# A change to a kernel

A Trainium2 kernel in Tile for eight cores. Each change is traced through the code before it is run; then its result is given, and at the end why.

## The inputs

From the reference program:

~~~python
D_MODEL = 1024
BATCH = 1
SEQ = 2048
DEPTH = 2
N_META = 16
BLOCK = 128
N_PAD = BLOCK - N_META
NORM_EPS = 1e-6
NEG = -1e30
SB_HEADS = 8
SB_DIM = 64
SB_WIDTH = SB_HEADS * SB_DIM
MLA_HEADS = 8
MLA_Q_LORA = 256
MLA_KV_LORA = 128
MLA_NOPE = 64
MLA_ROPE = 32
MLA_V = 64
MLA_WIDTH = MLA_HEADS * MLA_V
ROPE_BASE = 10000.0
SWA_HEADS = 16
SWA_KV_HEADS = 2
SWA_DIM = 64
SWA_WINDOW = 128
SWA_WIDTH = SWA_HEADS * SWA_DIM
EVEN_SPLITS = [SB_WIDTH, SB_WIDTH, SB_WIDTH, SB_WIDTH,
               MLA_Q_LORA, MLA_KV_LORA, MLA_ROPE, MLA_WIDTH]
EVEN_IN = sum(EVEN_SPLITS)
EVEN_OUT = SB_WIDTH + MLA_WIDTH
ODD_SPLITS = [SWA_WIDTH, SWA_KV_HEADS * SWA_DIM, SWA_KV_HEADS * SWA_DIM, SWA_WIDTH]
ODD_IN = sum(ODD_SPLITS)
ODD_OUT = SWA_WIDTH
kernel_name = "hybrid_stickbreak_mla_swa_meta"
_drawn_inputs = setup_float32
def setup_float32(seed: int = 0) -> dict:
    key = jax.random.key(0)
    ks = jax.random.split(key, 13)
    ne = (DEPTH + 1) // 2
    no = DEPTH // 2
    f32 = jnp.float32
    def w(k, shape, fan_in):
        return jax.random.normal(k, shape, f32) * (fan_in ** -0.5)
    def gain(k, shape):
        return 1.0 + 0.05 * jax.random.normal(k, shape, f32)
    return {
        "x": jax.random.normal(ks[0], (BATCH, SEQ, D_MODEL), f32),
        "meta": jax.random.normal(ks[1], (N_META, D_MODEL), f32),
        "norm_g": gain(ks[2], (DEPTH, D_MODEL)),
        "final_g": gain(ks[3], (D_MODEL,)),
        "ev_w_in": w(ks[4], (ne, D_MODEL, EVEN_IN), D_MODEL),
        "ev_q_norm_g": gain(ks[5], (ne, MLA_Q_LORA)),
        "ev_kv_norm_g": gain(ks[6], (ne, MLA_KV_LORA)),
        "ev_w_uq": w(ks[7], (ne, MLA_Q_LORA, MLA_HEADS * (MLA_NOPE + MLA_ROPE)), MLA_Q_LORA),
        "ev_w_ukv": w(ks[8], (ne, MLA_KV_LORA, MLA_HEADS * (MLA_NOPE + MLA_V)), MLA_KV_LORA),
        "ev_w_out": w(ks[9], (ne, EVEN_OUT, D_MODEL), EVEN_OUT),
        "od_w_in": w(ks[10], (no, D_MODEL, ODD_IN), D_MODEL),
        "od_sinks": 0.5 * jax.random.normal(ks[11], (no, SWA_HEADS), f32),
        "od_w_out": w(ks[12], (no, ODD_OUT, D_MODEL), ODD_OUT),
    }
def setup_float32(seed=0):
    import zlib
    import numpy as np
    out = dict(_drawn_inputs(seed))
    spreads = {}
    factors = {'meta': 2.861, 'ev_q_norm_g': 8.0, 'ev_kv_norm_g': 8.0, 'od_sinks': 11.127}
    for name, (base, spread) in spreads.items():
        noise = np.random.default_rng([zlib.crc32(name.encode()), seed]).standard_normal(out[name].shape)
        drawn = base * np.exp(spread * noise) if base else spread * noise
        out[name] = __import__('jax').numpy.asarray(drawn.astype(out[name].dtype))
    for name, factor in factors.items():
        out[name] = (out[name] * factor).astype(out[name].dtype)
    return out
def setup_inputs():
    return {k: jnp.asarray(v).astype(jnp.bfloat16) for k, v in setup_float32(0).items()}
~~~

## The kernel

This version passes the check below. Parts that the changes do not touch are left out, as marked.

~~~python
import numpy as np
import concourse.bass as bass
import concourse.tile as tile
from concourse import mybir
BF = mybir.dt.bfloat16
F16 = mybir.dt.float16
F32 = mybir.dt.float32
AF = mybir.ActivationFunctionType
ALU = mybir.AluOpType
AX = mybir.AxisListType
NEG = -30000.0
L = 2064
LP = 2176
EPS = 1e-6
# ... lines 15 to 20 left out
def _tables():
    t = {}
    pos = np.arange(L, dtype=np.float64)
    inv = 10000.0 ** (-np.arange(16, dtype=np.float64) / 16)
# ... lines 25 to 28 left out
    csk = np.zeros((8, 64, 272), np.float32)
# ... lines 30 to 35 left out
    ident = np.eye(128)
# ... lines 37 to 68 left out
def kernel(tc, ins, outs):
    from contextlib import ExitStack
    with ExitStack() as stack:
        _body(stack, tc, ins, outs)
def _body(stack, tc, ins, outs):
    nc = tc.nc
    pid = nc.partition_id()
    T = {k: nc.inline_tensor(v, name="tb_" + k) for k, v in _tables().items()}
    out = outs[0]
# ... lines 78 to 91 stand in the diff
    spp = SPP.__enter__()
    XP = tc.sbuf_pool(name="xpool", bufs=1)
    xp = XP.__enter__()
    xT = xp.tile([128, 8, L], BF, name="xT")
# ... lines 96 to 99 left out
    gcol = P.tile([128, 16], BF, name="gcol")
    S.dma_start(out=gcol[:], in_=ins["norm_g"][:, :].rearrange("l (k p) -> p (l k)", p=128))
    w5b = xp.tile([128, 8, 320], BF, name="w5b")
    win = ins["ev_w_in"][0].rearrange("(k p) n -> p k n", p=128)
    for i, off in enumerate((0, 512, 1024, 1536, 2464)):
        S.dma_start(out=w5b[:, :, i * 64 : (i + 1) * 64], in_=win[:, :, ds(pid * 64 + off, 64)])
    cst = P.tile([128, 1172], F16, name="cst")
    G.dma_start(out=cst[:], in_=T["cst"][:, :])
    ident, mts, ntri, mb, ones = cst[:, 0:128], cst[:, 128:256], cst[:, 256:384], cst[:, 384:656], cst[:, 656:784]
    mcur, m01 = cst[:, 784:912], cst[:, 912:1040]
    erep, bm4 = cst[:, 1040:1168], cst[:, 1168:1172]
    wcb = xp.tile([128, 8, 416], BF, name="wcb")
    nc.sync.dma_start(out=wcb[:], in_=win[:, :, 2048:2464])
    qS = P.tile([128, L], F16, name="qS")
# ... lines 114 to 117 left out
    gc = P.tile([128, 3], BF, name="gc")
# ... lines 119 to 124 left out
    qM = P.tile([128, L], F16, name="qM")
    kM = P.tile([128, LP], F16, name="kM")
    vM = P.tile([128, 17, 65], BF, name="vM")
    G.memset(qM[96:128, :], 0.0)
    G.memset(kM[96:128, :], 0.0)
    V.memset(kM[0:96, L:], 0.0)
    G.memset(kM[96:97, :], 1.0)
    G.memset(vM[:, :, 64:65], 1.0)
    V.memset(vM[:, 16, 0:64], 0.0)
    gf = P.tile([128, 16], F32, name="gf")
    V.tensor_copy(gf[:], gcol[:])
# ... lines 136 to 149 stand in the diff
        V.tensor_copy(wc[:, :, 432:448], wc[:, :, 384:400])
        V.tensor_copy(wuq[:, :, 96:112], wuq[:, :, 80:96])
        V.tensor_copy(wuq[:, :, 112:128], wuq[:, :, 64:80])
    vS = P.tile([128, 17, 64], BF, name="vS")
    V.memset(vS[:, 16, :], 0.0)
    gT = P.tile([128, L], F16, name="gT")
    rbc = xp.tile([128, L], F16, name="rbc")
    rtk = xp.tile([128, 17], F32, name="rtk")
    ones1 = ones[:, 0:1]
    def squares(src, n, pool, bufs):
        sq = pool.tile([128, 8, n], BF, name="sq%d" % n, bufs=bufs)
        S.activation(sq[:, 0:4, :], src[:, 0:4, :], AF.Square)
        V.tensor_tensor(sq[:, 4:8, :], src[:, 4:8, :], src[:, 4:8, :], ALU.mult)
        return sq
    def colsum(dst, sq, a, w):
        for k in range(8):
            PE.matmul(dst, sq[:, k, a : a + w], ones1, start=k == 0, stop=k == 7)
    def rsq(ps, rows, ncol, inv, r=None):
        if r is None:
            r = W.tile([128, 16], F32, name="rsq", bufs=4)[:rows, :ncol]
        V.tensor_scalar(r, ps, inv, EPS, ALU.mult, ALU.add)
        G.tensor_tensor(r, r, nph[:rows, :ncol], ALU.pow)
        return r
    def diag(r, tiles):
        d = W.tile([128, 512], F16, name="dg", bufs=2)
# ... lines 175 to 204 stand in the diff
        V.scalar_tensor_tensor(
            vS[:tw, 4 * p : 4 * p + nt, :],
            vp[:tw, 0 : nt * 64].rearrange("p (a d) -> p a d", d=64),
            0.5,
            r.unsqueeze(2).to_broadcast([tw, nt, 64]),
            ALU.mult,
            ALU.mult,
        )
    def qrange(c):
        return (0, 16) if c < 0 else (16 + 512 * c, 512)
    def blocks(c):
        t0, n = qrange(c)
# ... lines 217 to 219 left out
        for j in range(4 * c + 5):
            off = max(0, 128 * j - t0)
            dg = None
            if j >= 4 * c:
                dg = (off, min(512, 128 * j + 128 - t0))
            r.append((j, 128, off, off // 128 * 128, dg))
        return r
    cown = xp.tile([128, 4, 256], F16, name="cown")
    G.memset(cown[:, 3, :], 0.0)
    sp = {}
    for c in range(-1, 4):
        for j, kn, off, p0, dg in blocks(c):
            n = qrange(c)[1]
            sp[c, j] = spp.tile([128, n - p0], F16, name="sp_%d_%d" % (c, j)), p0
            if off > p0:
                G.memset(sp[c, j][0][:, 0 : off - p0], 0.0)
# ... lines 236 to 242 stand in the diff
            s = sp[c, j][0]
            S.activation(s[:kn, off - p0 : n - p0], z[:kn, : n - off], AF.Softplus)
            if dg:
                u0, w = t0 + dg[0] - 128 * j, dg[1] - dg[0]
# ... lines 247 to 340 stand in the diff
        def cs_(a):
            return cmeta[:, a, :] if c < 0 else call[:, r0 : r0 + 4, a, 128 * h : 128 * h + 128]
        def sh(ap):
            return ap if c < 0 else ap.rearrange("p (a f) -> p a f", a=4)
        if c >= 0:
            V.tensor_copy(sh(ckv[:, q0 : q0 + n]), cs_(2))
            V.tensor_copy(sh(kM[64:96, q0 : q0 + n]), call[0:32, r0 : r0 + 4, 3, 128 * h : 128 * h + 128])
# ... lines 348 to 360 stand in the diff
        for i in range(nb):
            PE.matmul(vp[:bn, i * 64 : (i + 1) * 64], ckv[:, 512 * c + 128 * i : 512 * c + 128 * i + bn], wukv[:, 64:128], start=True, stop=True)
        V.tensor_scalar_mul(vM[:bn, 4 * c : 4 * c + nb, 0:64], vp[:bn, 0 : 64 * nb].rearrange("p (a d) -> p a d", d=64), 0.5)
    nm = P.tile([128, 17], F16, name="nm")
    V.memset(nm[:], 0.0)
    def row_maxima(c):
        q0, n = qrange(c)
        tiles = [16] if c < 0 else range(4 * c, 4 * c + 4)
        for i in tiles:
            t0, tn = (0, 16) if i == 16 else (16 + 128 * i, 128)
            ncol = t0 + tn
            pm = W.tile([128, 5], F32, name="pm", bufs=3)
            np_ = 0
            for c0 in range(0, ncol, 512):
                c1 = min(c0 + 512, ncol)
                z = zt()
                lo, hi = max(c0, t0), min(c1, ncol)
                msk = lo < hi
                PE.matmul(z[:tn, : c1 - c0], qM[:, t0 : t0 + tn], kM[:, c0:c1], start=True, stop=not msk)
                if msk:
                    PE.matmul(z[:tn, lo - c0 : hi - c0], ident[:tn, :tn], mts[:tn, lo - t0 : hi - t0], start=False, stop=True)
                V.tensor_reduce(pm[:tn, np_ : np_ + 1], z[:tn, : c1 - c0], axis=AX.X, op=ALU.max)
# ... lines 383 to 398 stand in the diff
    nc.sync.dma_start(out=wo0[0:64], in_=ins["ev_w_out"][0, 0:512].rearrange("(h d) n -> d h n", d=64))
    nc.sync.dma_start(out=wo0[64:128], in_=ins["ev_w_out"][0, 512:1024].rearrange("(h d) n -> d h n", d=64))
    wi1 = L1.tile([128, 8, 2304], BF, name="wi1")
    nc.sync.dma_start(out=wi1[:], in_=ins["od_w_in"][0].rearrange("(k p) n -> p k n", p=128))
    fg = L1.tile([128, 1024], BF, name="fg")
    nc.sync.dma_start(out=fg[:], in_=ins["final_g"][:].unsqueeze(0).to_broadcast([128, 1024]))
    skb = L1.tile([128, 16], BF, name="skb")
    nc.sync.dma_start(out=skb[:], in_=ins["od_sinks"][0:1, :].to_broadcast([128, 16]))
    skf = L1.tile([128, 16], F32, name="skf")
# ... lines 408 to 422 left out
    vmt = L1.tile([16, 2, 65], F16, name="vmt")
    V.memset(vmt[:, :, 64:65], 1.0)
    vm4 = L1.tile([128, 2, 4, 65], F16, name="vm4")
    kvall = L1.tile([128, 17, 256], F16, name="kvall")
    V.memset(kvall[:, 0, :], 0.0)
    wo1 = L1.tile([128, 8, 1024], BF, name="wo1")
    nc.sync.dma_start(out=wo1[:], in_=ins["od_w_out"][0].rearrange("(k p) n -> p k n", p=128))
    ab = [P.tile([128, 8, 144], BF, name="ab0"), P.tile([128, 8, 128], BF, name="ab1")]
    rx = [L1.tile([128, 8, 144], BF, name="rx0"), L1.tile([128, 8, 128], BF, name="rx1")]
    ot, done = {}, {}
    def attend(c, head):
        q0, n = qrange(c)
        nt = max(1, n // 128)
# ... lines 436 to 445 stand in the diff
            u0 = q0 + off - 128 * j
            if head == 0:
                s, sp0 = sp[c, j]
                PE.matmul(z[:kn, :m], kS[:, 128 * j : 128 * j + kn], qS[:, q0 + off : q0 + n], start=True, stop=False)
                PE.matmul(z[:kn, :m], ntri[:kn, :kn], s[:kn, off - sp0 : n - sp0], start=False, stop=True)
            else:
# ... lines 452 to 468 stand in the diff
        if head == 0:
            V.tensor_copy(t[:tw, 0:nt, 0:64], ov)
        else:
# ... lines 472 to 477 stand in the diff
            if c < 0:
                om = W.tile([128, 16], BF, name="om", bufs=1)
                V.tensor_tensor(om[:], tp[:, :16], gT[:, 0:16], ALU.mult)
                V.tensor_copy(ab[0][:, :, 0:16], om[:].unsqueeze(1).to_broadcast([128, 8, 16]))
            else:
                h, r0 = c // 2, 4 * (c % 2)
                V.tensor_tensor(
                    ab[h][:, r0 : r0 + 4, 16 - 16 * h : 144 - 16 * h],
                    tp[:, 0:512].rearrange("p (a f) -> p a f", a=4),
                    gT[:, q0 : q0 + n].rearrange("p (a f) -> p a f", a=4),
# ... lines 488 to 512 stand in the diff
        c0 = 16 - 16 * h
# ... lines 514 to 519 stand in the diff
                for k in range(8):
                    PE.matmul(hp[:, u * 256 : u * 256 + n], wo0[:, k, (m + u) * 128 : (m + u + 1) * 128], rx[h][:, k, :], start=k == 0, stop=k == 7)
# ... lines 522 to 570 stand in the diff
            gp = pt()
            for m in range(4):
                for k in range(8):
                    PE.matmul(gp[:, m * 128 : (m + 1) * 128], wi1[:, k, 1280 + (4 * w + m) * 128 : 1280 + (4 * w + m + 1) * 128], hg[:, k, c0:n], start=k == 0, stop=k == 7)
            gs = L1.tile([128, 4, 128], F16, name="gs", bufs=2)
            V.tensor_tensor(gs[:], gp[:].rearrange("p (a f) -> p a f", a=4), rbb, ALU.mult)
            th = L1.tile([128, 4, 128], F16, name="th", bufs=2)
            S.activation(th[:], gs[:], AF.Tanh, scale=0.5)
            V.scalar_tensor_tensor(gT1[:, 4 * w : 4 * w + 4, :], th[:], 1.0, gs[:], ALU.add, ALU.mult)
        for w in range(2):
            qp = pt()
            for m in range(4):
                for k in range(8):
                    PE.matmul(qp[:, m * 128 : (m + 1) * 128], wi1[:, k, (4 * w + m) * 128 : (4 * w + m + 1) * 128], hg[:, k, c0:n], start=k == 0, stop=k == 7)
            qv = q1[h][0:64, 8 * w : 8 * w + 8, :].rearrange("p (a u) f -> p u a f", u=2)
# ... lines 586 to 603 stand in the diff
                z = zt()
                PE.matmul(z[:, 0:272], q1[h][:, u, :], k1[h][:, g, :], start=True, stop=True)
                om = FP.tile([128, 272], F32, name="omk", bufs=5)
                V.tensor_tensor_reduce(out=om[:], in0=z[:, 0:272], in1=mb, scale=1.0, scalar=-1e30, op0=ALU.add, op1=ALU.max, accum_out=m1[:, e : e + 1])
                oms.append(om)
            sk = skf[:, 4 * w : 4 * w + 4]
            V.tensor_tensor(m1[:, 0:4], m1[:, 0:4], sk, ALU.max)
            V.tensor_scalar_mul(m1[:, 4:8], m1[:, 0:4], -1.0)
            V.tensor_tensor(esk[:], m1[:, 4:8], sk, ALU.add)
# ... lines 613 to 621 stand in the diff
                PE.transpose(tp[:, e * 256 + 128 : e * 256 + 256], pe[:, 144:272, e], identb[:])
# ... lines 623 to 632 stand in the diff
                PE.matmul(oe, pT[:, e * 256 + 128 : e * 256 + 256], v1[h][:, 1, g, :], start=False, stop=False)
                PE.matmul(oe, pT[:, 1024:1152], vm4[:, g, e, :], start=False, stop=True)
            ov = o[:, 0:260].rearrange("p (a d) -> p a d", d=65)
            den = W.tile([128, 4], F32, name="den", bufs=2)
            V.tensor_tensor(den[:], ov[:, :, 64], esk[:], ALU.add)
            V.tensor_scalar_mul(den[:], den[:], 2.0)
# ... lines 639 to 674 stand in the diff
            V.scalar_tensor_tensor(fin[:, w * 512 : (w + 1) * 512], fps[w][:], r[:, 0:1], fg[:, w * 512 : (w + 1) * 512], ALU.mult, ALU.mult)
        ev = FP.tile([128, 8, 1024], BF, name="ev")
        exchange(ev[:], fin[:], "f", repeat="R p f -> S p R f")
# ... lines 678 to 688 stand in the diff
~~~

## The check

Each version is built for the chip and then run in the instruction-level simulator with its race detector on. The run must end, and the outputs must be finite and agree with the reference within bounds. A version can fail by a data race, a semaphore race, a deadlock, NaN or inf, wrong values, a read of memory that it has not written, or a refusal by the build. The simulator fills memory that was never written with NaN and refuses most reads of bytes that still belong to an earlier tile. Tile gives a tile its slot at its first write; tiles of one tag take their slots in the order in which the code first writes them, while other ready work may be reordered; a deadlock over slots is found when the kernel is built.

## Change 1, to the kernel above

~~~diff
--- before.py
+++ after.py
@@ -78,14 +78,14 @@
     ds = bass.ds
     GR = [list(range(8))]
     V, S, G, PE = nc.vector, nc.scalar, nc.gpsimd, nc.tensor
-    stack.enter_context(tc.manual_schedule(engines={mybir.EngineType.Pool}))
+    stack.enter_context(tc.manual_schedule(engines={mybir.EngineType.Pool, mybir.EngineType.PE, mybir.EngineType.DVE, mybir.EngineType.Activation}))
     P = stack.enter_context(tc.sbuf_pool(name="persist", bufs=1))
     W = stack.enter_context(tc.sbuf_pool(name="work", bufs=3))
     PS = stack.enter_context(tc.psum_pool(name="ps", bufs=2))
     def zt(dt=F32):
         return PS.tile([128, 512], dt, name="z", bufs=4)
-    def at():
-        return PS.tile([128, 512], F32, name="acc", bufs=2)
+    def at(i):
+        return PS.tile([128, 512], F32, name="acc%d" % i, bufs=1)
     def pt(dt=F32):
         return PS.tile([128, 512], dt, name="pj", bufs=2)
     SPP = tc.sbuf_pool(name="spp", bufs=1, side="right")
@@ -136,14 +136,17 @@
     identb = P.tile([128, 128], BF, name="identb")
     V.tensor_copy(identb[:], ident)
     gcf = P.tile([128, 3], F32, name="gcf")
-    V.tensor_copy(gcf[:], gc[:])
     nph = P.tile([128, 16], F32, name="nph")
     V.memset(nph[:], -0.5)
     w5 = xp.tile([128, 8, 320], F16, name="w5")
-    for k in range(8):
-        V.tensor_scalar_mul(w5[:, k, :], w5b[:, k, :], gf[:, k : k + 1])
+    def scale_w5():
+        for k in range(5):
+            V.tensor_scalar_mul(w5[:, k, :], w5b[:, k, :], gf[:, k : k + 1])
+        for k in range(5, 8):
+            S.mul(w5[:, k, :], w5b[:, k, :], gf[:, k : k + 1])
     wc = xp.tile([128, 8, 448], F16, name="wc")
     def scale_wc():
+        V.tensor_copy(gcf[:], gc[:])
         for k in range(8):
             V.tensor_scalar_mul(wc[:, k, 0:416], wcb[:, k, :], gf[:, k : k + 1])
         V.tensor_copy(wc[:, :, 416:432], wc[:, :, 400:416])
@@ -175,30 +178,40 @@
         for i, (c0, n) in enumerate(tiles):
             V.tensor_scalar_mul(d[:, c0 : c0 + n], ident[:, :n], r[:, i : i + 1])
         return d
-    def project(p):
-        c0, n = 512 * p, min(512, L - 512 * p)
-        nt, tw = max(1, n // 128), min(128, n)
+    proj = {}
+    def dims(p):
+        n = min(512, L - 512 * p)
+        return 512 * p, n, max(1, n // 128), min(128, n)
+    def norms(p):
+        c0, n, nt, tw = dims(p)
         sq = squares(xT[:, :, c0 : c0 + n], n, xp, 2 if n == 512 else 1)
+        rp = at(0)
+        for i in range(nt):
+            colsum(rp[:tw, i : i + 1], sq, 128 * i, tw)
+        proj[p] = rsq(rp[:tw, 0:nt], tw, nt, 1.0 / 1024, rtk[:tw, 4 * p : 4 * p + nt])
+    def products(p):
+        c0, n, nt, tw = dims(p)
+        r = proj[p]
         qk = zt()
         for k in range(8):
             PE.matmul(qk[:, :n], w5[:, k, 0:128], xT[:, k, c0 : c0 + n], start=k == 0, stop=k == 7)
-        rp = at()
+        d = W.tile([128, 512], F16, name="dg", bufs=2)
         for i in range(nt):
-            colsum(rp[:tw, i : i + 1], sq, 128 * i, tw)
-        r = rsq(rp[:tw, 0:nt], tw, nt, 1.0 / 1024, rtk[:tw, 4 * p : 4 * p + nt])
+            V.tensor_scalar_mul(d[:tw, i * 128 : i * 128 + tw], ident[:tw, :tw], r[:, i : i + 1])
+        rb = at(1)
+        PE.matmul(rb[:, :n], ones[:tw, :], d[:tw, :n], start=True, stop=True)
+        S.copy(rbc[:, c0 : c0 + n], rb[:, :n])
         gg = zt()
         for k in range(8):
             PE.matmul(gg[:, :n], w5[:, k, 192:320], xT[:, k, c0 : c0 + n], start=k == 0, stop=k == 7)
-        d = W.tile([128, 512], F16, name="dg", bufs=2)
-        for i in range(nt):
-            V.tensor_scalar_mul(d[:tw, i * 128 : i * 128 + tw], ident[:tw, :tw], r[:, i : i + 1])
-        rb = at()
-        PE.matmul(rb[:, :n], ones[:tw, :], d[:tw, :n], start=True, stop=True)
-        S.copy(rbc[:, c0 : c0 + n], rb[:, :n])
         vp = pt()
         for i in range(nt):
             for k in range(8):
                 PE.matmul(vp[:tw, i * 64 : (i + 1) * 64], xT[:, k, c0 + 128 * i : c0 + 128 * i + tw], w5[:, k, 128:192], start=k == 0, stop=k == 7)
+        proj[p] = r, qk, gg, vp
+    def evacuate(p):
+        c0, n, nt, tw = dims(p)
+        r, qk, gg, vp = proj[p]
         V.scalar_tensor_tensor(qS[0:64, c0 : c0 + n], qk[0:64, :n], 0.125, rbc[0:64, c0 : c0 + n], ALU.mult, ALU.mult)
         V.tensor_tensor(kS[0:64, c0 : c0 + n], qk[64:128, :n], rbc[64:128, c0 : c0 + n], ALU.mult)
         V.tensor_tensor(gT[:, c0 : c0 + n], gg[:, :n], rbc[:, c0 : c0 + n], ALU.mult)
@@ -236,7 +249,11 @@
     def pass_a(c):
         t0, n = qrange(c)
         nt = max(1, n // 128)
-        bs = at()
+        bs = at(c % 2)
+        late = []
+        def sums(j, s, p0):
+            for i in range(p0 // 128, nt):
+                PE.matmul(bs[:, i * 17 + j : i * 17 + j + 1], s[:, i * 128 - p0 : i * 128 - p0 + 128], ones1, start=True, stop=True, skip_group_check=True)
         for j, kn, off, p0, dg in blocks(c):
             z = zt()
             PE.matmul(z[:kn, : n - off], kS[:, 128 * j : 128 * j + kn], qS[:, t0 + off : t0 + n], start=True, stop=True)
@@ -247,94 +264,131 @@
                 v = s[:kn, dg[0] - p0 : dg[1] - p0]
                 V.tensor_tensor(v, v, m01[:kn, u0 : u0 + w], ALU.mult)
             if c >= 0:
-                for i in range(p0 // 128, nt):
-                    PE.matmul(bs[:, i * 17 + j : i * 17 + j + 1], s[:kn, i * 128 - p0 : i * 128 - p0 + 128], ones[:kn, 0:1], start=True, stop=True, skip_group_check=True)
-        if c >= 0:
-            bt = W.tile([128, 4, 17], F16, name="bt", bufs=2)
-            V.memset(bt[:], 0.0)
-            for i in range(4):
-                V.tensor_copy(bt[:, i, 0 : 4 * c + i + 2], bs[:, i * 17 : i * 17 + 4 * c + i + 2])
-            tp = PS.tile([128, 1024], F16, name="pj", bufs=2)
-            for i in range(4):
-                PE.transpose(tp[:17, i * 128 : (i + 1) * 128], bt[:, i, :], ident)
-            V.tensor_copy(qS[64:81, t0 : t0 + 512], tp[:17, 0:512])
-    project(0)
-    project(1)
-    scale_wc()
+                late.append((j, s, p0))
+                if len(late) > 3:
+                    sums(*late.pop(0))
+            yield
+        if c < 0:
+            return
+        bt = W.tile([128, 4, 17], F16, name="bt", bufs=2)
+        V.memset(bt[:], 0.0)
+        for x in late:
+            sums(*x)
+            yield
+        for i in range(4):
+            V.tensor_copy(bt[:, i, 0 : 4 * c + i + 2], bs[:, i * 17 : i * 17 + 4 * c + i + 2])
+        yield
+        tp = PS.tile([128, 1024], F16, name="pj", bufs=2)
+        for i in range(4):
+            PE.transpose(tp[:17, i * 128 : (i + 1) * 128], bt[:, i, :], ident)
+        V.tensor_copy(qS[64:81, t0 : t0 + 512], tp[:17, 0:512])
+        yield
+    def weave(*gens):
+        gens = list(gens)
+        while gens:
+            for g in list(gens):
+                try:
+                    next(g)
+                except StopIteration:
+                    gens.remove(g)
+    def chain(*gens):
+        for g in gens:
+            yield from g
+    def open_exchange(dst, stream):
+        cm = tc.collective(replica_groups=GR, shared_outs=[dst], sems=1, stream=stream)
+        cc = cm.__enter__()
+        def send(src, **kw):
+            (recv,) = cc.sems
+            inc = cc.remote_dma_broadcast_einops(dst, src, remote_sem=recv, **kw)
+            cc.wait_inc(recv, inc, acquire=[dst])
+            cm.__exit__(None, None, None)
+        return send
+    def exchange(dst, src, stream, **kw):
+        open_exchange(dst, stream)(src, **kw)
+    norms(0)
+    scale_w5()
+    products(0)
+    norms(1)
+    evacuate(0)
+    products(1)
+    norms(2)
+    evacuate(1)
+    products(2)
+    norms(3)
+    evacuate(2)
     G.dma_start(out=kS[64:81, 0:L], in_=T["step"][:, :])
     csq = xp.tile([128, L], F16, name="csq")
     G.dma_start(out=csq[64:128, :], in_=T["csq"][:, :])
     csk = xp.tile([64, 272], F32, name="csk")
     G.dma_start(out=csk[:], in_=T["csk"][ds(pid, 1), :].rearrange("o (p f) -> (o p) f", p=64))
-    pass_a(-1)
-    pass_a(0)
-    for p in range(2, 5):
-        project(p)
+    scale_wc()
+    weave(chain(pass_a(-1), pass_a(0)))
+    products(3)
+    norms(4)
+    evacuate(3)
+    products(4)
+    evacuate(4)
     own = P.tile([128, 8, 272], BF, name="own")
     orb = xp.tile([128, 272], F16, name="orb")
+    cmeta = xp.tile([128, 4, 16], F16, name="cmeta")
+    call = xp.tile([128, 8, 4, 256], F16, name="call")
+    send_c = open_exchange(call[:], "c")
     V.tensor_copy(own[:, :, 0:16], xT[:, :, 0:16])
     V.tensor_copy(orb[:, 0:16], rbc[:, 0:16])
     for h in range(2):
         st = pid * 128 + (16 + 1024 * h)
         V.tensor_copy(own[:, :, 16 + 128 * h : 144 + 128 * h], xT[:, :, ds(st, 128)])
         V.tensor_copy(orb[:, 16 + 128 * h : 144 + 128 * h], rbc[:, ds(st, 128)])
-    cmeta = xp.tile([128, 4, 16], F16, name="cmeta")
-    otl = [(0, 16), (16, 128), (144, 128)]
-    craw = []
-    rp = at()
-    for m in range(3):
-        cp = pt()
+    def latents():
+        otl = [(0, 16), (16, 128), (144, 128)]
+        craw, sqs = [], []
+        for m in range(3):
+            cp = pt()
+            for k in range(8):
+                PE.matmul(cp[:, :272], wc[:, k, m * 128 : (m + 1) * 128], own[:, k, :], start=k == 0, stop=k == 7)
+            cr = xp.tile([128, 272], F32, name="craw%d" % m)
+            V.tensor_tensor(cr[:], cp[:, :272], orb[:], ALU.mult)
+            craw.append(cr)
+            sq = xp.tile([128, 272], BF, name="csq%d" % m)
+            S.activation(sq[:], cr[:], AF.Square)
+            sqs.append(sq)
+            if m == 2:
+                yield
+        kp = pt()
         for k in range(8):
-            PE.matmul(cp[:, :272], wc[:, k, m * 128 : (m + 1) * 128], own[:, k, :], start=k == 0, stop=k == 7)
-        cr = xp.tile([128, 272], F32, name="craw%d" % m)
-        V.tensor_tensor(cr[:], cp[:, :272], orb[:], ALU.mult)
-        craw.append(cr)
-    sqs = []
-    for m in range(3):
-        sq = xp.tile([128, 272], BF, name="csq%d" % m)
-        S.activation(sq[:], craw[m][:], AF.Square)
-        sqs.append(sq)
-    kp = pt()
-    for k in range(8):
-        PE.matmul(kp[:64, :272], wc[:, k, 384:448], own[:, k, :], start=k == 0, stop=k == 7)
-    V.tensor_tensor(csk[:], csk[:], orb[0:64, :], ALU.mult)
-    kr = xp.tile([64, 272], F32, name="kr")
-    V.tensor_tensor(kr[:], kp[:64, :272], csk[:], ALU.mult)
-    V.tensor_tensor(cmeta[0:32, 3, :], kr[0:32, 0:16], kr[32:64, 0:16], ALU.add)
-    V.tensor_tensor(cown[0:32, 3, :], kr[0:32, 16:272], kr[32:64, 16:272], ALU.add)
-    for i, (o0, n) in enumerate(otl):
-        PE.matmul(rp[:n, i : i + 1], sqs[0][:, o0 : o0 + n], ones1, start=True, stop=False)
-        PE.matmul(rp[:n, i : i + 1], sqs[1][:, o0 : o0 + n], ones1, start=False, stop=True)
-        PE.matmul(rp[:n, 3 + i : 4 + i], sqs[2][:, o0 : o0 + n], ones1, start=True, stop=True)
-    rs_ = W.tile([128, 16], F32, name="rsq", bufs=4)
-    V.memset(rs_[:], 1.0)
-    for a, inv in ((0, 1.0 / 256), (3, 1.0 / 128)):
-        V.tensor_scalar(rs_[:16, a : a + 1], rp[:16, a : a + 1], inv, EPS, ALU.mult, ALU.add)
-        V.tensor_scalar(rs_[:, a + 1 : a + 3], rp[:, a + 1 : a + 3], inv, EPS, ALU.mult, ALU.add)
-    G.tensor_tensor(rs_[:, 0:6], rs_[:, 0:6], nph[:, 0:6], ALU.pow)
-    for a, ms in ((0, (0, 1)), (3, (2,))):
-        d = diag(rs_[:, a : a + 3], otl)
-        rb = pt()
-        PE.matmul(rb[:, :272], ones, d[:, :272], start=True, stop=True)
-        for m in ms:
-            V.scalar_tensor_tensor(cmeta[:, m, :], craw[m][:, 0:16], gcf[:, m : m + 1], rb[:, 0:16], ALU.mult, ALU.mult)
-            V.scalar_tensor_tensor(cown[:, m, :], craw[m][:, 16:272], gcf[:, m : m + 1], rb[:, 16:272], ALU.mult, ALU.mult)
-    call = xp.tile([128, 8, 4, 256], F16, name="call")
-    def exchange(dst, src, stream, **kw):
-        with tc.collective(replica_groups=GR, shared_outs=[dst], sems=1, stream=stream) as cc:
-            (recv,) = cc.sems
-            inc = cc.remote_dma_broadcast_einops(dst, src, remote_sem=recv, **kw)
-            cc.wait_inc(recv, inc, acquire=[dst])
-    exchange(call[:], cown[:], "c", repeat="R p a f -> S p R a f")
-    with tc.manual_schedule(engines={mybir.EngineType.Activation}):
-        for c in range(1, 4):
-            pass_a(c)
-        th0 = xp.tile([128, L], F16, name="th0")
-        S.activation(th0[:], gT[:], AF.Tanh, scale=0.5)
-    V.scalar_tensor_tensor(gT[:], th0[:], 1.0, gT[:], ALU.add, ALU.mult)
+            PE.matmul(kp[:64, :272], wc[:, k, 384:448], own[:, k, :], start=k == 0, stop=k == 7)
+        rp = pt()
+        for i, (o0, n) in enumerate(otl):
+            PE.matmul(rp[:n, i : i + 1], sqs[0][:, o0 : o0 + n], ones1, start=True, stop=False)
+            PE.matmul(rp[:n, i : i + 1], sqs[1][:, o0 : o0 + n], ones1, start=False, stop=True)
+            PE.matmul(rp[:n, 3 + i : 4 + i], sqs[2][:, o0 : o0 + n], ones1, start=True, stop=True)
+        rs_ = W.tile([128, 16], F32, name="rsq", bufs=4)
+        V.memset(rs_[:], 1.0)
+        for a, inv in ((0, 1.0 / 256), (3, 1.0 / 128)):
+            V.tensor_scalar(rs_[:16, a : a + 1], rp[:16, a : a + 1], inv, EPS, ALU.mult, ALU.add)
+            V.tensor_scalar(rs_[:, a + 1 : a + 3], rp[:, a + 1 : a + 3], inv, EPS, ALU.mult, ALU.add)
+        G.tensor_tensor(rs_[:, 0:6], rs_[:, 0:6], nph[:, 0:6], ALU.pow)
+        V.tensor_tensor(csk[:], csk[:], orb[0:64, :], ALU.mult)
+        kr = xp.tile([64, 272], F32, name="kr")
+        V.tensor_tensor(kr[:], kp[:64, :272], csk[:], ALU.mult)
+        V.tensor_tensor(cmeta[0:32, 3, :], kr[0:32, 0:16], kr[32:64, 0:16], ALU.add)
+        V.tensor_tensor(cown[0:32, 3, :], kr[0:32, 16:272], kr[32:64, 16:272], ALU.add)
+        yield
+        yield
+        for a, ms in ((0, (0, 1)), (3, (2,))):
+            d = diag(rs_[:, a : a + 3], otl)
+            rb = pt()
+            PE.matmul(rb[:, :272], ones, d[:, :272], start=True, stop=True)
+            for m in ms:
+                V.scalar_tensor_tensor(cown[:, m, :], craw[m][:, 16:272], gcf[:, m : m + 1], rb[:, 16:272], ALU.mult, ALU.mult)
+                V.scalar_tensor_tensor(cmeta[:, m, :], craw[m][:, 0:16], gcf[:, m : m + 1], rb[:, 0:16], ALU.mult, ALU.mult)
+            yield
+        send_c(cown[:], repeat="R p a f -> S p R a f")
+        V.tensor_copy(ckv[:, 0:16], cmeta[:, 2, :])
+        V.tensor_copy(kM[64:96, 0:16], cmeta[0:32, 3, :])
+        yield
     ckv = xp.tile([128, L], F16, name="ckv")
-    V.tensor_copy(ckv[:, 0:16], cmeta[:, 2, :])
-    V.tensor_copy(kM[64:96, 0:16], cmeta[0:32, 3, :])
+    weave(latents(), pass_a(1))
     def mla_proj(c):
         q0, n = qrange(c)
         h, r0 = c // 2, 4 * (c % 2)
@@ -348,13 +402,13 @@
         qp = pt()
         for k in range(2):
             PE.matmul(sh(qp[:, :n]), wuq[:, k, :], cs_(k), start=k == 0, stop=k == 1)
-        S.mul(qM[0:64, q0 : q0 + n], qp[0:64, :n], 96.0 ** -0.5)
+        V.tensor_scalar_mul(qM[0:64, q0 : q0 + n], qp[0:64, :n], 96.0 ** -0.5)
         rr = xp.tile([128, 512], F32, name="ft", bufs=2)
         V.tensor_tensor(rr[64:128, :n], qp[64:128, :n], csq[64:128, q0 : q0 + n], ALU.mult)
         V.tensor_tensor(qM[64:96, q0 : q0 + n], rr[64:96, :n], rr[96:128, :n], ALU.add)
         kp = pt()
         PE.matmul(sh(kp[:64, :n]), wukv[:, 0:64], cs_(2), start=True, stop=True)
-        S.copy(kM[0:64, q0 : q0 + n], kp[0:64, :n])
+        V.tensor_copy(kM[0:64, q0 : q0 + n], kp[0:64, :n])
     def mla_v(c):
         nb, bn = (1, 16) if c == 4 else (4, 128)
         vp = pt()
@@ -383,16 +437,27 @@
                 np_ += 1
                 yield
             V.tensor_reduce(nm[:tn, i : i + 1], pm[:tn, :np_], axis=AX.X, op=ALU.max, negate=True)
+        yield
         row = pt()
         for u, i in enumerate(tiles):
             tn = 16 if i == 16 else 128
             PE.matmul(row[0:1, u * 128 : u * 128 + tn], nm[:tn, i : i + 1], ident[:tn, :tn], start=True, stop=True)
         S.copy(qM[96:97, q0 : q0 + n], row[0:1, :n])
         yield
-    for c in range(-1, 4):
-        mla_proj(c)
-    for c in range(5):
-        mla_v(c)
+    def mla_all():
+        for c in range(-1, 4):
+            mla_proj(c)
+            yield
+        for c in range(5):
+            mla_v(c)
+            yield
+    def tanh_gates():
+        S.activation(rbc[:], gT[:], AF.Tanh, scale=0.5)
+        V.scalar_tensor_tensor(gT[:], rbc[:], 1.0, gT[:], ALU.add, ALU.mult)
+        yield
+    weave(pass_a(2))
+    weave(pass_a(3), mla_all())
+    weave(tanh_gates())
     XP.__exit__(None, None, None)
     L1 = stack.enter_context(tc.sbuf_pool(name="l1", bufs=1))
     wo0 = L1.tile([128, 8, 1024], BF, name="wo0")
@@ -436,10 +501,16 @@
         tw = min(128, n)
         if head == 0:
             ot[c] = P.tile([128, 4, 128], BF, name="ot%d" % c)
-        o = at()
+        o = at(head)
         ow = 64 + head
-        first = True
         bl = blocks(c)
+        late = []
+        state = [True]
+        def values(bi, j, kn, p0, a):
+            vv = vS[:kn, j, :] if head == 0 else vM[:kn, j, :]
+            for i in range(p0 // 128, nt):
+                PE.matmul(o[:tw, i * ow : (i + 1) * ow], a[:kn, i * 128 : i * 128 + tw], vv, start=state[0], stop=bi == len(bl) - 1, skip_group_check=True)
+                state[0] = False
         for bi, (j, kn, off, p0, dg) in enumerate(bl):
             z = zt()
             m = n - off
@@ -452,17 +523,19 @@
                 PE.matmul(z[:kn, :m], kM[:, 128 * j : 128 * j + kn], qM[:, q0 + off : q0 + n], start=True, stop=not dg)
                 if dg:
                     PE.matmul(z[:kn, : dg[1] - off], ident[:kn, :kn], mcur[:kn, u0 : u0 + dg[1] - off], start=False, stop=True)
-            a = W.tile([128, 512], BF, name="a", bufs=4)
+            a = W.tile([128, 512], BF, name="a%d" % head, bufs=4)
             if off > p0:
                 V.memset(a[:kn, p0:off], 0.0)
             S.activation(a[:kn, off:n], z[:kn, :m], AF.Exp)
             if dg and head == 0:
                 v = a[:kn, dg[0] : dg[1]]
                 G.affine_select(v, v, pattern=[[1, dg[1] - dg[0]]], compare_op=ALU.is_gt, fill=0.0, base=u0, channel_multiplier=-1)
-            vv = vS[:kn, j, :] if head == 0 else vM[:kn, j, :]
-            for i in range(p0 // 128, nt):
-                PE.matmul(o[:tw, i * ow : (i + 1) * ow], a[:kn, i * 128 : i * 128 + tw], vv, start=first, stop=bi == len(bl) - 1, skip_group_check=True)
-                first = False
+            late.append((bi, j, kn, p0, a))
+            if len(late) > 2:
+                values(*late.pop(0))
+            yield
+        for x in late:
+            values(*x)
             yield
         ov = o[:tw, 0 : nt * ow].rearrange("p (a d) -> p a d", d=ow)
         t = ot[c]
@@ -472,6 +545,7 @@
             rd = W.tile([128, 4], F32, name="rd", bufs=2)
             V.reciprocal(rd[:tw, 0:nt], ov[:, :, 64])
             V.tensor_tensor(t[:tw, 0:nt, 64:128], ov[:, :, 0:64], rd[:tw, 0:nt].unsqueeze(2).to_broadcast([tw, nt, 64]), ALU.mult)
+            yield
             tp = PS.tile([128, 1024], BF, name="pj", bufs=2)
             for i in range(nt):
                 PE.transpose(tp[:, i * 128 : i * 128 + tw], t[:tw, i, :], identb[:tw, :tw])
@@ -488,25 +562,17 @@
                     ALU.mult,
                 )
         yield
-    def weave(*gens):
-        gens = list(gens)
-        while gens:
-            for g in list(gens):
-                try:
-                    next(g)
-                except StopIteration:
-                    gens.remove(g)
-    A2A = dict(rearrange="R p S f -> S p R f")
-    for c in range(-1, 2):
-        weave(attend(c, 0), row_maxima(c))
-    for c in range(-1, 2):
-        weave(attend(c, 1))
-    exchange(rx[0][:], ab[0][:], "a", **A2A)
-    for c in range(2, 4):
-        weave(attend(c, 0), row_maxima(c))
+    def send_half(h):
+        exchange(rx[h][:], ab[h][:], "a", rearrange="R p S f -> S p R f")
+        yield
+    weave(chain(*[attend(c, 0) for c in range(-1, 2)]), chain(*[row_maxima(c) for c in range(-1, 2)]))
+    weave(
+        chain(attend(-1, 1), attend(0, 1), attend(1, 1), send_half(0)),
+        chain(attend(2, 0), attend(3, 0)),
+        chain(row_maxima(2), row_maxima(3)),
+    )
     SPP.__exit__(None, None, None)
     FP = stack.enter_context(tc.sbuf_pool(name="fpool", bufs=1, side="right"))
-    weave(attend(2, 1))
     oo = out[0].rearrange("(h r p) f -> h p r f", h=2, p=128)
     def layer1(h):
         n = 144 - 16 * h
@@ -514,6 +580,7 @@
         x0 = 0 if h == 0 else 144
         h1 = L1.tile([128, 8, n], BF, name="h1_%d" % h)
         hg = L1.tile([128, 8, n], F16, name="hg_%d" % h)
+        sq = L1.tile([128, 8, n], BF, name="sq%d" % n)
         for m in range(0, 8, 2):
             hp = pt()
             for u in range(2):
@@ -522,49 +589,43 @@
             V.tensor_tensor(h1[:, m : m + 2, :], hp[:].rearrange("p (a f) -> p a f", a=2)[:, :, :n], own[:, m : m + 2, x0 : x0 + n], ALU.add)
             for u in range(2):
                 V.tensor_scalar_mul(hg[:, m + u, :], h1[:, m + u, :], gf[:, 8 + m + u : 9 + m + u])
-        sq = squares(h1[:], n, L1, 1)
-        yield
+            S.activation(sq[:, m : m + 2, :], h1[:, m : m + 2, :], AF.Square)
+            yield
         tl = [(0, 16), (16, 128)] if h == 0 else [(0, 128)]
-        rp = at()
+        kp = pt()
+        for k in range(8):
+            PE.matmul(kp[:, :n], wi1[:, k, 1024:1152], hg[:, k, :], start=k == 0, stop=k == 7)
+        rp = zt()
         rs = W.tile([128, 16], F32, name="rsq", bufs=4)
         V.memset(rs[:], 1.0)
         for i, (a, w) in enumerate(tl):
             colsum(rp[:w, i : i + 1], sq, a, w)
             V.tensor_scalar(rs[:w, i : i + 1], rp[:w, i : i + 1], 1.0 / 1024, EPS, ALU.mult, ALU.add)
         G.tensor_tensor(rs[:, 0:2], rs[:, 0:2], nph[:, 0:2], ALU.pow)
+        vp = pt()
+        for k in range(8):
+            PE.matmul(vp[:, 0:128], hg[:, k, c0:n], wi1[:, k, 1152:1280], start=k == 0, stop=k == 7)
+        if h == 0:
+            for k in range(8):
+                PE.matmul(vp[:16, 128:256], hg[:, k, 0:16], wi1[:, k, 1152:1280], start=k == 0, stop=k == 7)
         d = diag(rs, tl)
-        rbp = pt()
+        rbp = zt()
         PE.matmul(rbp[:, :n], ones, d[:, :n], start=True, stop=True)
         rb = L1.tile([128, n], F16, name="rb1_%d" % h)
         S.copy(rb[:], rbp[:, :n])
-        rv = rs[:, 1 - h : 2 - h]
         kvx = L1.tile([128, 256], F16, name="kvx_%d" % h)
-        kp = pt()
-        for k in range(8):
-            PE.matmul(kp[:, :n], wi1[:, k, 1024:1152], hg[:, k, :], start=k == 0, stop=k == 7)
+        V.tensor_scalar_mul(kvx[:, 128:256], vp[:, 0:128], rs[:, 1 - h : 2 - h])
         V.tensor_tensor(kvx[:, 0:128], kp[:, c0:n], rb[:, c0:n], ALU.mult)
-        vp = pt()
-        for k in range(8):
-            PE.matmul(vp[:, 0:128], hg[:, k, c0:n], wi1[:, k, 1152:1280], start=k == 0, stop=k == 7)
-        V.tensor_scalar_mul(kvx[:, 128:256], vp[:, 0:128], rv)
+        exchange(kvall[:, 1 + 8 * h : 9 + 8 * h, :], kvx[:], "k", repeat="R p f -> S p R f")
         if h == 0:
+            V.tensor_scalar_mul(vmt[:, :, 0:64], vp[:16, 128:256].rearrange("p (a d) -> p a d", d=64), rs[:16, 0:1])
             for e in range(2):
                 for g in range(2):
                     V.tensor_tensor(k1[e][0:64, g, 128:144], kp[64 * g : 64 * g + 64, 0:16], rb[64 * g : 64 * g + 64, 0:16], ALU.mult)
-        exchange(kvall[:, 1 + 8 * h : 9 + 8 * h, :], kvx[:], "k", repeat="R p f -> S p R f")
+        yield
         for g in range(2):
             S.copy(k1[h][0:64, g, 144:272], kvx[64 * g : 64 * g + 64, 0:128])
         S.copy(v1[h][:, 1, :, 0:64], kvx[:, 128:256].rearrange("p (a d) -> p a d", d=64))
-        yield
-        if h == 0:
-            vp = pt()
-            for k in range(8):
-                PE.matmul(vp[:16, 0:128], hg[:, k, 0:16], wi1[:, k, 1152:1280], start=k == 0, stop=k == 7)
-            V.tensor_scalar_mul(vmt[:, :, 0:64], vp[:16, 0:128].rearrange("p (a d) -> p a d", d=64), rs[:16, 0:1])
-            vr = pt()
-            PE.matmul(vr[:, 0:130], erep[:16, :], vmt[:].rearrange("p a d -> p (a d)"), start=True, stop=True)
-            for g in range(2):
-                V.tensor_tensor(vm4[:, g], vr[:, g * 65 : g * 65 + 65].unsqueeze(1).to_broadcast([128, 4, 65]), bm4.unsqueeze(2).to_broadcast([128, 4, 65]), ALU.mult)
         gT1 = FP.tile([128, 8, 128], BF, name="gT1_%d" % h)
         rbb = rb[:, c0:n].unsqueeze(1).to_broadcast([128, 4, 128])
         def gate(w):
@@ -586,18 +647,25 @@
             for u in range(2):
                 V.scalar_tensor_tensor(qv[:, u], qp[64 * u : 64 * u + 64, :].rearrange("p (a f) -> p a f", a=4), 0.125, rbb[64 * u : 64 * u + 64], ALU.mult, ALU.mult)
             yield
+        if h == 0:
+            vr = pt()
+            PE.matmul(vr[:, 0:130], erep[:16, :], vmt[:].rearrange("p a d -> p (a d)"), start=True, stop=True)
+            for g in range(2):
+                V.tensor_tensor(vm4[:, g], vr[:, g * 65 : g * 65 + 65].unsqueeze(1).to_broadcast([128, 4, 65]), bm4.unsqueeze(2).to_broadcast([128, 4, 65]), ALU.mult)
+        gate(0)
+        yield
+        gate(1)
+        yield
         pv = pid + 8 * h
         V.tensor_copy(k1[h][0:64, 0, 0:128], kvall[0:64, ds(pv, 1), 0:128].rearrange("p o f -> p (o f)"))
         V.tensor_copy(k1[h][0:64, 1, 0:128], kvall[64:128, ds(pv, 1), 0:128].rearrange("p o f -> p (o f)"))
         V.tensor_copy(v1[h][:, 0, :, 0:64], kvall[:, ds(pv, 1), 128:256].rearrange("p o (a d) -> p (o a) d", d=64))
-        yield
         oT1 = FP.tile([128, 8, 128], BF, name="oT1_%d" % h)
-        fps = []
         def soft(w):
             g = w // 2
             m1 = W.tile([128, 8], F32, name="m1", bufs=3)
-            esk = W.tile([128, 4], F32, name="esk", bufs=3)
-            pe = L1.tile([128, 272, 4], BF, name="pe", bufs=2)
+            esk = W.tile([128, 4], F32, name="esk", bufs=4)
+            pe = L1.tile([128, 272, 4], BF, name="pe", bufs=3)
             oms = []
             for e in range(4):
                 u = 4 * w + e
@@ -613,9 +681,8 @@
             for e in range(4):
                 S.activation(pe[:, :, e], oms[e][:], AF.Exp, bias=m1[:, 4 + e : 5 + e])
             S.activation(esk[:], esk[:], AF.Exp)
-            return pe, esk
-        def mix(w, pe, esk):
-            g = w // 2
+            return w, pe, esk
+        def turn(w, pe, esk):
             tp = PS.tile([128, 1024], BF, name="pj", bufs=2)
             for e in range(4):
                 PE.transpose(tp[:, e * 256 : e * 256 + 128], pe[:, 0:128, e], identb[:])
@@ -623,10 +690,13 @@
             tm = PS.tile([128, 1024], BF, name="z", bufs=4)
             PE.transpose(tm[:, 0:128], pe[:, 128:160, :].rearrange("p a b -> p (a b)"), identb[:])
             pT = FP.tile([128, 1152], BF, name="pT", bufs=2)
-            S.copy(pT[:, 1024:1152], tm[:, 0:128])
             V.tensor_copy(pT[:, 0:640], tp[:, 0:640])
             S.copy(pT[:, 640:1024], tp[:, 640:1024])
-            o = at()
+            S.copy(pT[:, 1024:1152], tm[:, 0:128])
+            return w, pT, esk
+        def mix(w, pT, esk):
+            g = w // 2
+            o = zt()
             for e in range(4):
                 oe = o[:, e * 65 : (e + 1) * 65]
                 PE.matmul(oe, pT[:, e * 256 : e * 256 + 128], v1[h][:, 0, g, :], start=True, stop=False)
@@ -639,36 +709,55 @@
             V.reciprocal(den[:], den[:])
             o1 = L1.tile([128, 4, 64], BF, name="o1", bufs=2)
             V.tensor_tensor(o1[:], ov[:, :, 0:64], den[:].unsqueeze(2).to_broadcast([128, 4, 64]), ALU.mult)
+            return w, o1
+        def flip(w, o1):
             tp = PS.tile([128, 1024], BF, name="pj", bufs=2)
             for i in range(2):
                 PE.transpose(tp[:, i * 128 : (i + 1) * 128], o1[:, 2 * i : 2 * i + 2, :].rearrange("p a d -> p (a d)"), identb[:])
             V.tensor_tensor(oT1[:, 2 * w : 2 * w + 2, :], tp[:, 0:256].rearrange("p (a f) -> p a f", a=2), gT1[:, 2 * w : 2 * w + 2, :], ALU.mult)
-        s0 = soft(0)
-        gate(0)
-        yield
-        s1 = soft(1)
-        mix(0, *s0)
-        gate(1)
-        yield
-        s2_ = soft(2)
-        mix(1, *s1)
-        yield
-        s3 = soft(3)
-        mix(2, *s2_)
-        yield
-        mix(3, *s3)
-        yield
+        fps = []
+        def final(w, ks):
+            if len(fps) <= w:
+                fps.append(at(w))
+                for k in range(4):
+                    PE.matmul(fps[w][:, k * 128 : (k + 1) * 128], h1[:, 4 * w + k, c0:n], identb[:], start=k == 0, stop=False, skip_group_check=True)
+            for k in ks:
+                PE.matmul(fps[w][:], oT1[:, k, :], wo1[:, k, w * 512 : (w + 1) * 512], start=False, stop=k == 7, skip_group_check=True)
+        a0 = soft(0)
+        yield
+        a1 = soft(1)
+        b0 = turn(*a0)
+        yield
+        a2 = soft(2)
+        c0_ = mix(*b0)
+        b1 = turn(*a1)
+        yield
+        a3 = soft(3)
+        flip(*c0_)
+        c1 = mix(*b1)
+        b2 = turn(*a2)
+        yield
+        final(0, range(0, 2))
+        final(1, range(0, 2))
+        flip(*c1)
+        c2 = mix(*b2)
+        b3 = turn(*a3)
+        yield
+        final(0, range(2, 4))
+        final(1, range(2, 4))
+        flip(*c2)
+        c3 = mix(*b3)
+        yield
+        final(0, range(4, 6))
+        final(1, range(4, 6))
+        flip(*c3)
+        final(0, range(6, 8))
+        final(1, range(6, 8))
         fin = FP.tile([128, 1024], BF, name="fin_%d" % h)
         s2 = W.tile([128, 4], F32, name="s2", bufs=2)
+        junk = L1.tile([128, 512], BF, name="junk", bufs=1)
         for w in range(2):
-            fp = zt()
-            fps.append(fp)
-            for k in range(4):
-                PE.matmul(fp[:, k * 128 : (k + 1) * 128], h1[:, 4 * w + k, c0:n], identb[:], start=k == 0, stop=False, skip_group_check=True)
-            for k in range(8):
-                PE.matmul(fp[:], oT1[:, k, :], wo1[:, k, w * 512 : (w + 1) * 512], start=False, stop=k == 7, skip_group_check=True)
-            junk = L1.tile([128, 512], BF, name="junk", bufs=1)
-            S.activation(junk[:], fp[:], AF.Square, accum_out=s2[:, w : w + 1])
+            S.activation(junk[:], fps[w][:], AF.Square, accum_out=s2[:, w : w + 1])
         V.tensor_tensor(s2[:, 2:3], s2[:, 0:1], s2[:, 1:2], ALU.add)
         r = rsq(s2[:, 2:3], 128, 1, 1.0 / 1024)
         for w in range(2):
@@ -678,11 +767,16 @@
         for r in range(4):
             (S if h and r % 2 else nc.sync).dma_start(out=oo[h][:, 2 * r : 2 * r + 2], in_=ev[:, 2 * r : 2 * r + 2])
         yield
+    def paced(g, n):
+        for _ in g:
+            for _ in range(n + 1):
+                yield
+    def take(g, n):
+        for _ in range(n):
+            next(g)
+            yield
     halves = [layer1(0), layer1(1)]
-    for _ in range(2):
-        next(halves[0])
-    weave(attend(3, 1))
-    exchange(rx[1][:], ab[1][:], "a", **A2A)
-    for _ in range(3):
-        next(halves[0])
+    weave(attend(2, 1), paced(take(halves[0], 4), 2))
+    weave(chain(attend(3, 1), send_half(1)), paced(take(halves[0], 3), 4))
+    weave(take(halves[0], 3))
     weave(*halves)
~~~

### Trace

1. The diff, hunk by hunk.
 - (a) `manual_schedule` now covers Pool, PE, DVE and Activation. `at()` becomes `at(i)`, tags acc0 and acc1 with one buffer each; PSUM stays at z 4 + acc 2 + pj 2 = 8 banks.
 - (b) The `gcf` copy moves into `scale_wc`; `scale_w5` is split between DVE and ScalarE.
 - (c) `project` becomes `norms`/`products`/`evacuate`.
 - (d) `pass_a` becomes a generator with sums delayed by three blocks.
 - (e) `open_exchange` is added and the latents become a generator. `th0` goes, and `rbc` takes the tanh.
 - (f) `mla_proj` evacuates on DVE, and `row_maxima` gains a yield.
 - (g) `attend` uses tags a0 and a1 with four buffers each and delays its value matmuls by two blocks.
 - (h) The weaves are reordered, with `send_half`.
 - (i) `layer1` is reordered, with esk 3→4 and pe 2→3 buffers and `final` spread over acc0/acc1.
 - (j) Pacing is added at the end.

2. Projection. Can a PSUM slot be wanted before its last reader has been written? `products(0)` takes z slots 0 and 1, acc1 for `rb` and one pj. `norms(1)` takes acc0, whose earlier reader is the `rsq` of `norms(0)`. `evacuate(0)` precedes `products(1)`, which takes z 2 and 3. The last trip, p=4, has n=16, nt=1, tw=16. Every reader precedes the next writer in code order, so in-order engines make no cycle.

3. Names moved. `w5` is written by `scale_w5()` before `products(0)`. `gcf` is written in `scale_wc()`, before `latents` reads it. `S.mul(..., gf[:, k : k + 1])` takes an fp32 [128,1] scale; the Trainium skill's ScalarE page allows a per-partition pointer scale. `ckv` is created before the weave that first runs `latents`. These close.

4. `pass_a`. `sums` drops `:kn`. For c>=0, `blocks` appends kn=128 for every j, so nothing changes. For c=0, `pass_a(0)` reads keys up to 640, and `evacuate(0..2)` gave 1536. For c=1 it needs 1152, and all five pieces are done. The late list drains before `bt` reads `bs`. For i=0 the columns are j=0..4c+1, which are the 4c+2 columns read. The c=-1 call makes a tile that is never written. Values close.

5. Latents. pj has two slots: cp0, cp1, cp2, kp, rp, rb, rb. kp takes the slot of cp1 and rp that of cp2, both read by DVE in earlier lines. The two rb tiles need the slots of rp and kp, read by the `V.tensor_scalar` lines and the `kr` line above them. `send_c` comes after all four planes of `cown` are written: plane 3 before the yields, planes 0-2 in the loop. Opening the exchange earlier releases `call`, which nothing had used.

6. `attend` slots. At each new a-tile two late tiles are live, three after the write, and each tag has four buffers. Heads 0 and 1 hold acc0 and acc1. `ov` is read before the chain starts its next `attend`, so the single buffer is free. `start=state[0]` fires once per bank, on block 0, i=0; later columns meet clear bits, which matches the Trainium skill's PSUM page on `first_mm`. Closed.

7. `layer1` yields: four from the m loop, the fifth after the k exchange, 6 and 7 from queries, 8 and 9 from gates, 10 after `soft(0)`. The takes are 4, 3 and 3, so `final` first runs in segment 14, after `attend(3, 1)` has freed acc1. Half 1 reaches it ten rounds later. `final(0, range(0, 2))` reads oT1 0 and 1 from `flip(0)` one segment before; the last pair follows `flip(3)`. esk has three live at most, pe two, pT and o1 one each as written. kp and vp fill pj but are consumed in their segment. No cycle and no wrong operand here.

8. Exchange order: "c", "a" half 0, "k" half 0, "a" half 1, "k" half 1, "f" half 0, "f" half 1, in the same code order on every core. No core waits on a send that a peer has placed behind the matching wait.

9. Space. W grows: tag a was 4 × 1024, and a0 plus a1 are 8192, +4096. L1 grows: pe is 272·4·2 = 2176 per buffer, +2176. `th0` (4128) lies in XP, which has exited before L1 opens. Does the late phase still fit? P in bytes, without `wuq` and `wukv`: cst 2344, qS 4128, kS about 4352, qM 4128, kM 4352, vM 2210, vS 2176, gT 4128, own 4352, ab 4352, ot 5120, small ones about 470: about 42,110.

10. W: dg 2048, a0+a1 8192, the rest about 900: about 11,100. L1: wo0 16384, wi1 36864, fg 2048, skb/skf 96, vmt 260, vm4 1040, kvall 8704, wo1 16384, rx 4352, h1 4352, hg 4352, sq 4352, rb 544, kvx 1024, gs 2048, th 2048, pe 6528, o1 1024, junk 1024 give 113,428. The declarations of q1, k1 and v1 are left out, but their indices require 2·4096 + 2·1088 + 2·520 = 11,408 at two bytes. L1 is 124,836.

11. FP: omk 5·1088 = 5440, pT 4608, gT1 4096, oT1 4096, fin 4096, ev 16384: 38,720. Sum: 42,110 + 11,100 + 124,836 + 38,720 = 216,766 bytes. The Trainium skill's SBUF page gives about 208 KiB usable per partition, 212,992 bytes. The earlier code's total is 6272 less, 210,494, which fits. The new total is about 3.8 KB over.

12. Could the pools not coexist? P, W and L1 last to the end of `stack`, and FP opens beside L1 on the right. Before that, SPP with its sp tiles (3584 + 7680 + 11776 + 15872 + 32 = 38,944) stands in the same place. Every tile counted has its own name, hence its own slot, so the overrun stands unless the builder reuses bytes across names or reserves less than 16 KiB.

13. Weighing. Orders, slots and values close; the riskiest ordering change is acc1 passing from `attend(3, 1)` to `final`, closed by the take counts. What remains is the late-phase space sum, about 3.8 KB over the usable size, met at build on any schedule. The forecast is a build refusal for space, tempered by the approximate limit.

Verdict before the run: the build refuses it (chance of passing: 46 in 100).

### Result

The version was refused by the build.

~~~text
ValueError: Not enough space for pool "l1" with 122 kb per partition, max_allocated=0 in MemoryType.SB. There was 116.71875 kb per partition left
Pool allocated at kernel.py:462
~~~

## Trying a fix

Steps 9 to 12 found the SBUF overrun. "l1" is step 10's 124,836 bytes, padded to 122 kb (124,928), against 116.71875 kb (119,520), while SPP still stands. 5,408 bytes must go: one buffer each of `a0`, `a1` and `pe`, and the second `sq`.

~~~diff
--- before.py
+++ after.py
@@ -524,5 +524,5 @@
                 if dg:
                     PE.matmul(z[:kn, : dg[1] - off], ident[:kn, :kn], mcur[:kn, u0 : u0 + dg[1] - off], start=False, stop=True)
-            a = W.tile([128, 512], BF, name="a%d" % head, bufs=4)
+            a = W.tile([128, 512], BF, name="a%d" % head, bufs=3)
             if off > p0:
                 V.memset(a[:kn, p0:off], 0.0)
@@ -581,5 +581,5 @@
         h1 = L1.tile([128, 8, n], BF, name="h1_%d" % h)
         hg = L1.tile([128, 8, n], F16, name="hg_%d" % h)
-        sq = L1.tile([128, 8, n], BF, name="sq%d" % n)
+        sq = L1.tile([128, 8, n], BF, name="sq")
         for m in range(0, 8, 2):
             hp = pt()
@@ -666,5 +666,5 @@
             m1 = W.tile([128, 8], F32, name="m1", bufs=3)
             esk = W.tile([128, 4], F32, name="esk", bufs=4)
-            pe = L1.tile([128, 272, 4], BF, name="pe", bufs=3)
+            pe = L1.tile([128, 272, 4], BF, name="pe", bufs=2)
             oms = []
             for e in range(4):
~~~

The patch frees 2048 + 2176 + 2048 = 6272 bytes, 864 more than the shortfall; FP later has about 1 KB to spare. Each head holds three a-tiles, two late and one new. `turn` reads a `pe` before the second next `soft` writes, and half 0's `colsum` precedes half 1's `sq`, so no slot cycle appears. The build stopped before simulation, so a race or a fault in the new orders may still be hidden. Chance of passing: 76 in 100.

The patched version passed the check.

The run confirms that the patched version builds and passes; it was not run on a chip. The patch cures the fault for the check and keeps the change's orders. It gives up the fourth `a` slots, the third `pe` slot, and the second `sq`, which predates the change. No run tested the three cuts singly, and "about 1 KB to spare" stays an estimate. By the printed order `hg` could share a slot likewise, but no run tried it.

## Why change 1 failed

Space is claimed per pool and per name: each tag takes its largest tile times `bufs`, and every pool still open counts at once. P, W and the right-hand `spp` are all open when L1 asks. The change grew W through a second tag, and by a few bytes through a fourth `esk` buffer, and L1 through a third `pe` buffer. Before it, the single tag `a` and two `pe` buffers kept the same large tiles within the limit, by under one KiB.

On a chip. The build refuses this version, so no program exists and nothing reaches a chip.

The trace in hindsight. The forecast was right. Steps 9 to 12 decided it, with step 9 naming the two large growths behind the refusal. Step 11's "6272 less" for the earlier code leaves out the fourth `esk` buffer, 16 bytes before padding; the forecast does not turn on it.

Step 11's "about 3.8 KB over", which step 13 repeats, is false for the point where the build stopped: the shortage there is 5,408 bytes. Padding of L1 accounts for 92 bytes of the gap of about 1,600, and `spp`, which stands there in place of `fpool`, for 224. The remaining 1,300 or so lie in P, W or the usable size itself, which step 11 took as exactly 208 KiB; the message does not say which.

Step 10 sized q1, k1 and v1 from indices, since their declarations are left out. The result settles step 12's doubt: the bytes are not reused enough to fit. The patched version passed with the orders that steps 2 to 8 had closed.

To carry over. When a change splits a tag or raises `bufs` in pools that stay open late, add up the bytes of every pool open at once, the right-hand pool included, and compare the growth with the slack of the earlier kernel.
